# A change to a kernel

A Trainium2 kernel in Tile. Each change is traced through the code before it is run; then its result is given, and at the end why.

## The inputs

From the reference program:

~~~python
D_MODEL = 1024
BATCH = 1
SEQ = 1024
DEPTH = 1
GDN_HEADS = 4
GDN_HEAD_DIM = 128
GDN_WIDTH = GDN_HEADS * GDN_HEAD_DIM
GDN_CONV = 4
GDN_CHUNK = 64
DIL_HEADS = 8
DIL_HEAD_DIM = 64
DIL_WIDTH = DIL_HEADS * DIL_HEAD_DIM
DIL_PATTERNS = ((128, 1), (512, 4), (2048, 16))
BAND_BLOCK = 128
MIX_WIDTH = GDN_WIDTH + DIL_WIDTH
IN_COLS = 3 * GDN_WIDTH + GDN_WIDTH + 2 * GDN_HEADS + 3 * DIL_WIDTH
D_FF = 2816
FFN_CONV = 3
EPS = 1e-6
kernel_name = "hymba_gdn_dilated_convffn"
_drawn_inputs = setup_inputs
def setup_inputs(seed: int = 0) -> dict:
    key = jax.random.key(seed)
    ks = jax.random.split(key, 14)
    f32 = jnp.float32
    x = jax.random.normal(ks[0], (BATCH, SEQ, D_MODEL), f32)
    norm1_w = 1.0 + 0.02 * jax.random.normal(ks[1], (DEPTH, D_MODEL), f32)
    w_in = jax.random.normal(ks[2], (DEPTH, D_MODEL, IN_COLS), f32) * D_MODEL ** -0.5
    conv_qkv_w = jax.random.normal(ks[3], (DEPTH, GDN_CONV, 3 * GDN_WIDTH), f32) * GDN_CONV ** -0.5
    a_log = jnp.log(jax.random.uniform(ks[4], (DEPTH, GDN_HEADS), f32, 1.0, 16.0))
    dt = jnp.exp(jax.random.uniform(ks[5], (DEPTH, GDN_HEADS), f32, math.log(1e-3), math.log(1e-1)))
    dt_bias = dt + jnp.log(-jnp.expm1(-dt))
    gdn_norm_w = 1.0 + 0.02 * jax.random.normal(ks[6], (DEPTH, GDN_HEAD_DIM), f32)
    w_out = jax.random.normal(ks[7], (DEPTH, MIX_WIDTH, D_MODEL), f32) * MIX_WIDTH ** -0.5
    norm2_w = 1.0 + 0.02 * jax.random.normal(ks[8], (DEPTH, D_MODEL), f32)
    w_up = jax.random.normal(ks[9], (DEPTH, D_MODEL, 2 * D_FF), f32) * D_MODEL ** -0.5
    ffn_conv_w = jax.random.normal(ks[10], (DEPTH, FFN_CONV, 2 * D_FF), f32) * FFN_CONV ** -0.5
    w_down = jax.random.normal(ks[11], (DEPTH, D_FF, D_MODEL), f32) * D_FF ** -0.5
    final_norm_w = 1.0 + 0.02 * jax.random.normal(ks[12], (D_MODEL,), f32)
    return {"x": x, "norm1_w": norm1_w, "w_in": w_in, "conv_qkv_w": conv_qkv_w,
            "a_log": a_log, "dt_bias": dt_bias, "gdn_norm_w": gdn_norm_w, "w_out": w_out,
            "norm2_w": norm2_w, "w_up": w_up, "ffn_conv_w": ffn_conv_w, "w_down": w_down,
            "final_norm_w": final_norm_w}
def setup_inputs(seed=0):
    import zlib
    import numpy as np
    out = dict(_drawn_inputs(seed))
    spreads = {}
    factors = {'norm1_w': 3.633, 'gdn_norm_w': 6.476, 'norm2_w': 12.03, 'final_norm_w': 8.342}
    for name, (base, spread) in spreads.items():
        noise = np.random.default_rng([zlib.crc32(name.encode()), seed]).standard_normal(out[name].shape)
        drawn = base * np.exp(spread * noise) if base else spread * noise
        out[name] = __import__('jax').numpy.asarray(drawn.astype(out[name].dtype))
    for name, factor in factors.items():
        out[name] = (out[name] * factor).astype(out[name].dtype)
    return out
~~~

## The kernel

This version passes the check below.

~~~python
import numpy as np
from contextlib import ExitStack
import concourse.bass as bass
import concourse.tile as tile
from concourse import mybir
F32 = mybir.dt.float32
F32R = mybir.dt.float32r
AF = mybir.ActivationFunctionType
OP = mybir.AluOpType
AX = mybir.AxisListType
PSUM = bass.MemoryType.PSUM
DRAM = bass.MemoryType.DRAM
P = 128
S = 1024
KT = 8
H = 4
NCH = 8
FT = 22
DOWN_GROUP = 2
NEG = -1.0e30
EPS = 1e-6
NA = 19
def hybrid_layer(tc, I, out):
    nc = tc.nc
    es = ExitStack()
    cp = es.enter_context(tc.tile_pool(name="cp", bufs=1))
    xp = es.enter_context(tc.tile_pool(name="xp", bufs=1))
    wp = es.enter_context(tc.tile_pool(name="wp", bufs=1))
    ap_ = es.enter_context(tc.tile_pool(name="ap", bufs=1))
    dp = es.enter_context(tc.tile_pool(name="dp", bufs=1, space=DRAM))
    def A(name, dt=F32, shape=(P, 1024)):
        return ap_.tile(list(shape), dt, name=name, tag="A", bufs=NA)
    def X(name):
        return xp.tile([P, 1024], F32R, name=name, tag="X", bufs=16)
    def const(name, shape, src=None):
        t = cp.tile(list(shape), F32, name=name)
        if src is not None:
            nc.sync.dma_start(t, src)
        return t
    def split(src, hi, lo):
        nc.scalar.activation(hi, src, AF.Copy)
        nc.vector.tensor_tensor(lo, src, hi.bitcast(F32), op=OP.subtract)
    def mm3(dst, lhs, rhs, first, last):
        nc.tensor.matmul(dst, lhs[0], rhs[0], start=first, stop=False)
        nc.tensor.matmul(dst, lhs[0], rhs[1], start=False, stop=False)
        nc.tensor.matmul(dst, lhs[1], rhs[0], start=False, stop=last)
    def weight(src):
        st = wp.tile([P, 1024], F32, name="wst", tag="wst", bufs=2)
        nc.sync.dma_start(st, src)
        hi = wp.tile([P, 1024], F32R, name="whi", tag="whi", bufs=2)
        lo = wp.tile([P, 1024], F32R, name="wlo", tag="wlo", bufs=2)
        split(st, hi, lo)
        return hi, lo
    n1 = const("n1", [P, KT], I["n1"])
    ident = const("ident", [P, P], I["ident"])
    mhalf = const("mhalf", [P, NCH])
    nc.vector.memset(mhalf, -0.5)
    phalf = const("phalf", [P, NCH])
    nc.vector.memset(phalf, 0.5)
    def rsqrt(dst, src, n):
        nc.gpsimd.tensor_tensor(dst, src, mhalf[:, :n], op=OP.pow)
    mixer = dp.tile([8, P, S], F32, name="mixer")
    mdram = dp.tile([H, 32, 1024], F32, name="mdram")
    xdram = dp.tile([H, 32, 1024], F32, name="xdram")
    ab = ExitStack()
    sp = ab.enter_context(tc.tile_pool(name="sp", bufs=1))
    hfp = ab.enter_context(tc.tile_pool(name="hfp", bufs=3, space=PSUM))
    dnp = ab.enter_context(tc.tile_pool(name="dnp", bufs=5, space=PSUM))
    def hf(name="hf"):
        return hfp.tile([P, 512], F32, name=name, tag="hf")
    def dn(name="dn"):
        return dnp.tile([P, 512], F32, name=name, tag="dn")
    xs = []
    acc = A("acc")
    wk0 = []
    for k in range(KT):
        if k % 2 == 0:
            wst = wp.tile([P, 2, 384], F32, name="wst", tag="wst", bufs=2)
            nc.sync.dma_start(wst, I["w0"][k // 2])
        xt = A("xt")
        nc.sync.dma_start(xt, I["xT"][k * P:(k + 1) * P, :])
        if k % 2 == 0:
            whi = wp.tile([P, 2, 384], F32R, name="whi", tag="whi", bufs=2)
            wlo = wp.tile([P, 2, 384], F32R, name="wlo", tag="wlo", bufs=2)
            split(wst, whi, wlo)
            wk0.append((whi, wlo))
        hi = X("xhi")
        lo = X("xlo")
        nc.scalar.activation(hi, xt, AF.Copy, scale=n1[:, k:k + 1])
        nc.vector.scalar_tensor_tensor(lo, xt, n1[:, k:k + 1], hi.bitcast(F32), op0=OP.mult, op1=OP.subtract)
        xs.append((hi, lo))
        sq = A("sq")
        nc.scalar.activation(sq, xt, AF.Square)
        if k == 0:
            sq0 = sq
        elif k == 1:
            nc.gpsimd.tensor_tensor(acc, sq0, sq, op=OP.add)
        else:
            nc.gpsimd.tensor_tensor(acc, acc, sq, op=OP.add)
    ones = const("ones", [P, 8])
    nc.vector.memset(ones, 1.0)
    tri = const("tri", [P, P], I["tri"])
    gcw = const("gcw", [P, 12, 4], I["gcw"])
    gnw = const("gnw", [P, 1], I["gnw"])
    alog = const("alog", [P, H], bass.AP(tensor=I["a_log"].tensor, offset=I["a_log"].offset, ap=[[0, P], [1, H]]))
    dtb = const("dtb", [P, H], bass.AP(tensor=I["dt_bias"].tensor, offset=I["dt_bias"].offset, ap=[[0, P], [1, H]]))
    mk = sp.tile([P, 1888], F32, name="mk")
    nc.sync.dma_start(mk, I["mk"])
    gw2 = const("gw2", [P, 1])
    nc.vector.tensor_scalar(gw2, gnw, 0.5, None, op0=OP.mult)
    pst = [hf() for _ in range(3)] + [dn() for _ in range(3)]
    for k in range(KT):
        w = wk0[k // 2]
        for m in range(3):
            for h in range(2):
                sl = slice(h * 512, h * 512 + 512)
                wm = [t[:, k % 2, m * P:(m + 1) * P] for t in w]
                mm3(pst[2 * m + h], wm, [t[:, sl] for t in xs[k]], k == 0, k == KT - 1)
    ssp = dn()
    for c in range(NCH):
        nc.tensor.matmul(ssp[:, c:c + 1], acc[:, c * P:(c + 1) * P], ones[:, :1], start=True, stop=True)
    rst = const("rst", [P, NCH])
    nc.vector.tensor_scalar(rst, ssp[:, :NCH], 1.0 / 1024, EPS, op0=OP.mult, op1=OP.add)
    rsqrt(rst, rst, NCH)
    rstdB = const("rstdB", [P, S])
    for h in range(2):
        pb = dn()
        for c in range(4):
            i = 4 * h + c
            nc.tensor.transpose(pb[:, c * P:(c + 1) * P], rst[:, i:i + 1].to_broadcast([P, P]), ident)
        nc.vector.tensor_copy(rstdB[:, h * 512:h * 512 + 512], pb)
    def scaled(pair, name, by_class=False):
        t = A(name)
        for h in range(2):
            sl = slice(h * 512, h * 512 + 512)
            if by_class:
                nc.vector.tensor_tensor(t[:, sl].rearrange("p (n c u) -> p n u c", n=4, c=4),
                                        pair[h].rearrange("p (n u c) -> p n u c", n=4, c=4),
                                        rstdB[:, sl].rearrange("p (n u c) -> p n u c", n=4, c=4), op=OP.mult)
            else:
                nc.vector.tensor_tensor(t[:, sl], pair[h], rstdB[:, sl], op=OP.mult)
        return t
    def dense(widx):
        w = weight(I["wi"][widx])
        w = [t.rearrange("p (k m) -> p k m", k=KT) for t in w]
        pr = []
        for h in range(2):
            sl = slice(h * 512, h * 512 + 512)
            pt = hf()
            for k in range(KT):
                mm3(pt, [t[:, k, :] for t in w], [t[:, sl] for t in xs[k]], k == 0, k == KT - 1)
            pr.append(pt)
        return pr
    def conv_silu2(pair, j, name):
        xr = scaled(pair, "xr")
        y = A(name)
        nc.scalar.activation(y, xr, AF.Copy, scale=gcw[:, j, 3:4])
        for d in (1, 2, 3):
            nc.vector.scalar_tensor_tensor(y[:, d:], xr[:, :S - d], gcw[:, j, 3 - d:4 - d], y[:, d:],
                                           op0=OP.mult, op1=OP.add)
        nc.scalar.activation(xr, y, AF.Tanh, scale=0.5)
        nc.vector.scalar_tensor_tensor(y, xr, 1.0, y, op0=OP.add, op1=OP.mult)
        return y
    def silu2(pair, name):
        xr = scaled(pair, "xr")
        y = A(name)
        nc.scalar.activation(y, xr, AF.Tanh, scale=0.5)
        nc.vector.scalar_tensor_tensor(y, y, 1.0, xr, op0=OP.add, op1=OP.mult)
        return y
    def gdn_inputs(prs, h):
        return (conv_silu2(prs[0], 4 + h, "kT"), conv_silu2(prs[1], h, "qT"),
                conv_silu2(prs[2], 8 + h, "vT"), silu2(prs[3], "zz"))
    g0 = gdn_inputs([pst[0:2], pst[2:4], pst[4:6], dense(0)], 0)
    wst = sp.tile([P, KT, 8], F32, name="wba")
    nc.sync.dma_start(wst, I["wba"])
    wb2 = sp.tile([P, KT, 16], F32R, name="wb2")
    split(wst, wb2[:, :, :8], wb2[:, :, 8:])
    barow = A("barow")
    for h in range(2):
        sl = slice(h * 512, h * 512 + 512)
        pt = dn()
        for k in range(KT):
            for i in range(2):
                nc.tensor.matmul(pt[:16], wb2[:, k, :], xs[k][i][:, sl], start=k == 0 and i == 0,
                                 stop=k == KT - 1 and i == 1)
        nc.vector.tensor_tensor(barow[:16, sl], pt[:16], rstdB[:16, sl], op=OP.mult)
    pt = dn()
    for c in range(NCH):
        nc.tensor.transpose(pt[:, c * 16:(c + 1) * 16], barow[:16, c * P:(c + 1) * P], ident[:16, :16])
    bat = sp.tile([P, NCH, 16], F32, name="bat")
    nc.vector.tensor_copy(bat, pt[:, :128].rearrange("p (c j) -> p c j", c=NCH))
    ba = sp.tile([P, NCH, 8], F32, name="ba")
    nc.vector.tensor_tensor(ba, bat[:, :, :8], bat[:, :, 8:], op=OP.add)
    beta = sp.tile([P, NCH, H], F32, name="beta")
    nc.scalar.activation(beta, ba[:, :, :H], AF.Exp, scale=-1.0)
    nc.vector.tensor_scalar(beta, beta, 1.0, None, op0=OP.add)
    nc.vector.reciprocal(beta, beta)
    zt = sp.tile([P, NCH, H], F32, name="zt")
    nc.vector.tensor_tensor(zt, ba[:, :, H:], dtb[:, None, :].to_broadcast([P, NCH, H]), op=OP.add)
    az = sp.tile([P, NCH, H], F32, name="az")
    nc.scalar.activation(az, zt, AF.Abs)
    nc.scalar.activation(az, az, AF.Exp, scale=-1.0)
    nc.scalar.activation(az, az, AF.Ln, bias=1.0)
    nc.vector.scalar_tensor_tensor(az, zt, 0.0, az, op0=OP.max, op1=OP.add)
    ea = sp.tile([P, H], F32, name="ea")
    nc.scalar.activation(ea, alog, AF.Exp)
    g = sp.tile([P, NCH, H], F32, name="g")
    nc.vector.scalar_tensor_tensor(g, az, -1.0, ea[:, None, :].to_broadcast([P, NCH, H]), op0=OP.mult, op1=OP.mult)
    pt = dn()
    nc.tensor.matmul(pt[:, :NCH * H], tri, g.rearrange("p c h -> p (c h)"), start=True, stop=True)
    gc = sp.tile([P, NCH, H], F32, name="gc")
    nc.vector.tensor_copy(gc, pt[:, :NCH * H].rearrange("p (c h) -> p c h", c=NCH))
    def v8(t):
        return t.rearrange("p (c t) -> p c t", c=NCH)
    def small(name, n=NCH):
        return sp.tile([P, n], F32, name=name, tag=name, bufs=2)
    def gdn(h, kT, qT, vT, zz):
        dec = A("dec")
        gamB = A("gamB")
        gend = small("gend")
        for hh in range(2):
            c0 = 4 * hh
            sl = slice(hh * 512, hh * 512 + 512)
            pg = dn()
            for c in range(4):
                nc.tensor.transpose(pg[:, c * P:(c + 1) * P], gc[:, c0 + c, h:h + 1].to_broadcast([P, P]), ident)
            pv = pg.rearrange("p (c t) -> p c t", c=4)
            gcb = gc[:, c0:c0 + 4, h:h + 1]
            nc.vector.tensor_tensor(v8(dec)[:, c0:c0 + 4, :], pv, gcb.to_broadcast([P, 4, P]), op=OP.subtract)
            nc.vector.tensor_tensor(gend[:, c0:c0 + 4], pv[:, :, P - 1], gc[:, c0:c0 + 4, h], op=OP.subtract)
            nc.scalar.activation(gamB[:, sl], pg, AF.Exp)
        nc.gpsimd.affine_select(v8(dec), v8(dec), pattern=[[0, NCH], [1, P]], compare_op=OP.is_ge, fill=NEG,
                                base=0, channel_multiplier=-1)
        nc.scalar.activation(dec, dec, AF.Exp)
        eg = small("eg")
        nc.scalar.activation(eg, gend, AF.Exp)
        ge = small("ge")
        nc.vector.tensor_copy(ge, v8(gamB)[:, :, P - 1])
        ktok = A("ktok")
        vtok = A("vtok")
        sqk = A("sqk")
        sqq = A("sqq")
        for hh in range(2):
            sl = slice(hh * 512, hh * 512 + 512)
            for src, dst, fn in ((kT, ktok, AF.Copy), (qT, sqq, AF.Square), (vT, vtok, AF.Copy)):
                pt = dn()
                for c in range(4):
                    i = 4 * hh + c
                    nc.tensor.transpose(pt[:, c * P:(c + 1) * P], src[:, i * P:(i + 1) * P], ident)
                nc.scalar.activation(dst[:, sl], pt, fn)
        nc.gpsimd.tensor_tensor(sqk, ktok, ktok, op=OP.mult)
        ssk = small("ssk")
        ssq = small("ssq")
        nc.vector.tensor_reduce(ssk, v8(sqk), axis=AX.X, op=OP.add)
        nc.vector.tensor_reduce(ssq, v8(sqq), axis=AX.X, op=OP.add)
        nc.vector.tensor_scalar(ssk, ssk, 4.0 * EPS, None, op0=OP.add)
        nc.vector.tensor_scalar(ssq, ssq, 128.0, 512.0 * EPS, op0=OP.mult, op1=OP.add)
        rq = small("rq")
        rsqrt(rq, ssq, NCH)
        nk = small("nk")
        nc.gpsimd.tensor_tensor(nk, ssk, phalf, op=OP.pow)
        nc.vector.tensor_scalar(nk, nk, 0.5, None, op0=OP.mult)
        bp = small("bp")
        nc.vector.reciprocal(bp, ssk)
        nc.vector.tensor_tensor(bp, bp, beta[:, :, h], op=OP.mult)
        ke = small("ke")
        nc.vector.tensor_tensor(ke, bp, eg, op=OP.mult)
        ua = [A("ua", shape=(P, 4, 2, P)) for _ in range(2)]
        for c in range(NCH):
            cs = slice(c * P, (c + 1) * P)
            pt = dn()
            nc.tensor.matmul(pt[:, :P], kT[:, cs], kT[:, cs], start=True, stop=True)
            nc.tensor.matmul(pt[:, P:2 * P], kT[:, cs], qT[:, cs], start=True, stop=True)
            nc.vector.scalar_tensor_tensor(ua[c // 4][:, c % 4], pt[:, :2 * P].rearrange("p (a t) -> p a t", a=2),
                                           bp[:, c:c + 1], dec[:, None, cs].to_broadcast([P, 2, P]),
                                           op0=OP.mult, op1=OP.mult)
        def U(c, rows, cols):
            return ua[c // 4][rows, c % 4, 0, cols]
        nc.gpsimd.tensor_tensor(v8(vtok), v8(vtok), nk[:, :, None].to_broadcast([P, NCH, P]), op=OP.mult)
        nc.gpsimd.tensor_tensor(v8(ktok), v8(ktok), ke[:, :, None].to_broadcast([P, NCH, P]), op=OP.mult)
        nc.gpsimd.tensor_tensor(kT, kT, gamB, op=OP.mult)
        nc.gpsimd.tensor_tensor(qT, qT, gamB, op=OP.mult)
        md = mdram[h].rearrange("(c r) (j i) -> r j c i", r=4, j=32)
        for r in range(4):
            b = slice(32 * r, 32 * r + 32)
            for q in range(2):
                nc.sync.dma_start(md[r][:, 4 * q:4 * q + 4, :], ua[q][b, :, 0, b])
        mt = A("mt")
        nc.sync.dma_start(mt[:32], mdram[h])
        mt = mt[:32].rearrange("p (j i) -> p j i", j=32)
        xi_t = A("xi")
        xi = xi_t[:32].rearrange("p (i c) -> p i c", i=32)
        tmp_t = sp.tile([P, 256], F32, name="tmp", tag="tmp", bufs=2)
        tmp = tmp_t[:32]
        nc.gpsimd.memset(xi, 0.0)
        nc.gpsimd.affine_select(xi, xi, pattern=[[1, 32], [-1, 32]], compare_op=OP.not_equal, fill=1.0, base=0,
                                channel_multiplier=0)
        for j in range(31):
            ni, ncol = 31 - j, j + 1
            tv = tmp[:, :ni * ncol].rearrange("p (i c) -> p i c", i=ni)
            nc.vector.tensor_tensor(tv, mt[:, j, j + 1:, None].to_broadcast([32, ni, ncol]),
                                    xi[:, j, None, :ncol].to_broadcast([32, ni, ncol]), op=OP.mult)
            nc.vector.tensor_tensor(xi[:, j + 1:, :ncol], xi[:, j + 1:, :ncol], tv, op=OP.subtract)
        nc.sync.dma_start(xdram[h], xi_t[:32])
        x64 = sp.tile([P, NCH, 64], F32, name="x64")
        nc.gpsimd.memset(x64, 0.0)
        xd = xdram[h].rearrange("(c r) (i j) -> r i c j", r=4, i=32)
        for r in range(4):
            nc.sync.dma_start(x64[32 * r:32 * r + 32, :, 32 * (r % 2):32 * (r % 2) + 32], xd[r])
        yt = A("yt", shape=(P, NCH, P))
        nc.gpsimd.memset(yt, 0.0)
        for r in range(4):
            b = slice(32 * r, 32 * r + 32)
            o = 32 * (r % 2)
            nc.vector.transpose(yt[b, :, b], x64[b, :, o:o + 32])
        w1p = dn()
        w1v = w1p[:, :256].rearrange("p (c j) -> p c j", c=NCH)
        w1 = sp.tile([P, NCH, 32], F32, name="w1")
        for p in range(2):
            a, b = slice(64 * p, 64 * p + 32), slice(64 * p + 32, 64 * p + 64)
            for c in range(NCH):
                nc.tensor.matmul(w1v[b, c, :], U(c, a, b), x64[a, c, 0:32], start=True, stop=True)
            nc.scalar.activation(w1[b], w1v[b], AF.Copy)
        y1p = dn()
        y1v = y1p[:, :256].rearrange("p (c j) -> p c j", c=NCH)
        for p in range(2):
            a, b = slice(64 * p, 64 * p + 32), slice(64 * p + 32, 64 * p + 64)
            for c in range(NCH):
                nc.tensor.matmul(y1v[a, c, :], w1[b, c, :], yt[b, c, b], start=True, stop=True)
                if p == 0:
                    nc.tensor.matmul(y1v[b, c, :], yt[b, c, b], w1[b, c, :], start=True, stop=True)
            nc.scalar.activation(yt[a, :, b], y1v[a], AF.Copy, scale=-1.0)
        nc.scalar.activation(x64[32:64, :, 0:32], y1v[32:64], AF.Copy, scale=-1.0)
        lo, up = slice(0, 64), slice(64, 128)
        w2p = dn()
        w2v = w2p.rearrange("p (c j) -> p c j", c=NCH)
        for c in range(NCH):
            nc.tensor.matmul(w2v[up, c, :], U(c, lo, up), x64[lo, c, :], start=True, stop=True)
        w2 = sp.tile([P, NCH, 64], F32, name="w2")
        nc.scalar.activation(w2[up], w2v[up], AF.Copy)
        y2p = dn()
        y2v = y2p.rearrange("p (c j) -> p c j", c=NCH)
        for c in range(NCH):
            nc.tensor.matmul(y2v[lo, c, :], w2[up, c, :], yt[up, c, up], start=True, stop=True)
        nc.scalar.activation(yt[lo, :, up], y2v[lo], AF.Copy, scale=-1.0)
        osb = A("osb")
        st = None
        for c in range(NCH):
            cs = slice(c * P, (c + 1) * P)
            pt = dn()
            if c == 0:
                r = vtok[:, cs]
            else:
                nc.tensor.matmul(pt[:, 0:P], kT[:, cs], st, start=True, stop=True)
                r = sp.tile([P, P], F32, name="r", tag="r", bufs=2)
                nc.vector.tensor_tensor(r, vtok[:, cs], pt[:, 0:P], op=OP.subtract)
            nc.tensor.matmul(pt[:, P:2 * P], yt[:, c, :], r, start=True, stop=True)
            w = sp.tile([P, P], F32, name="w", tag="w", bufs=2)
            nc.vector.tensor_copy(w, pt[:, P:2 * P])
            if c < NCH - 1:
                nc.tensor.matmul(pt[:, 2 * P:3 * P], ktok[:, cs], w, start=True, stop=True)
                sn = sp.tile([P, P], F32, name="sn", tag="sn", bufs=3)
                if c == 0:
                    nc.vector.tensor_copy(sn, pt[:, 2 * P:3 * P])
                else:
                    nc.vector.scalar_tensor_tensor(sn, st, ge[:, c:c + 1], pt[:, 2 * P:3 * P],
                                                   op0=OP.mult, op1=OP.add)
            if c:
                nc.tensor.matmul(pt[:, 3 * P:], qT[:, cs], st, start=True, stop=False)
            nc.tensor.matmul(pt[:, 3 * P:], ua[c // 4][:, c % 4, 1, :], w, start=not c, stop=True)
            nc.scalar.activation(osb[:, cs], pt[:, 3 * P:], AF.Copy, scale=rq[:, c:c + 1])
            if c < NCH - 1:
                st = sn
        osq = A("osq")
        nc.gpsimd.tensor_tensor(osq, osb, osb, op=OP.mult)
        ms = small("ms")
        nc.vector.tensor_reduce(ms, v8(osq), axis=AX.X, op=OP.add)
        nc.vector.tensor_scalar(ms, ms, 1.0 / 128, EPS, op0=OP.mult, op1=OP.add)
        rsqrt(ms, ms, NCH)
        nc.gpsimd.tensor_tensor(v8(osb), v8(osb), ms[:, :, None].to_broadcast([P, NCH, P]), op=OP.mult)
        oT = A("oT")
        for hh in range(2):
            sl = slice(hh * 512, hh * 512 + 512)
            pt = dn()
            for c in range(4):
                i = 4 * hh + c
                nc.tensor.transpose(pt[:, c * P:(c + 1) * P], osb[:, i * P:(i + 1) * P], ident)
            nc.vector.scalar_tensor_tensor(oT[:, sl], pt, gw2, zz[:, sl], op0=OP.mult, op1=OP.mult)
        nc.sync.dma_start(mixer[h], oT)
    def att(pi, qT, kT, vT):
        vn = A("vn")
        vc = A("vc")
        for hh in range(2):
            sl = slice(hh * 512, hh * 512 + 512)
            for dst, fn in ((vn, lambda i: vT[:, i * P:(i + 1) * P]),
                            (vc, lambda i: vT[:, (i // 2) + 512 * (i % 2):(i // 2) + 512 * (i % 2) + 509:4])):
                pt = dn()
                for c in range(4):
                    nc.tensor.transpose(pt[:, c * P:(c + 1) * P], fn(4 * hh + c), ident)
                nc.scalar.activation(dst[:, sl], pt, AF.Copy)
        oT = A("oT")
        mx = sp.tile([P, NCH, 2], F32, name="mx", tag="mx", bufs=2)
        den = sp.tile([P, NCH, 2], F32, name="den", tag="den", bufs=2)
        for hh in range(2):
            po = dn("po")
            nb = 1 + hh
            pb = [A("pb", shape=(P, 4, nb, P)) if hh else
                  sp.tile([P, 4, nb, P], F32, name="pa", tag="pa", bufs=2) for _ in range(2)]
            for u in range(4):
                n = 4 * hh + u
                for e in range(2):
                    er = slice(64 * e, 64 * e + 64)
                    ps = dn()
                    qv = qT[er, n * P:(n + 1) * P]
                    k0 = max(n - 1, 0) * P
                    n1_ = (n + 1) * P - k0
                    nc.tensor.matmul(ps[:, :n1_], qv, kT[er, k0:k0 + n1_], start=True, stop=True)
                    n2_ = P * nb
                    for c in range(4):
                        nc.tensor.matmul(ps[32 * c:32 * c + 32, n1_:n1_ + n2_], qv[:, 32 * c:32 * c + 32],
                                         kT[er, c:c + 4 * (n2_ - 1) + 1:4], start=True, stop=True,
                                         tile_position=(64 * e, 32 * c))
                    wd = n1_ + n2_
                    sm = sp.tile([P, 512], F32, name="sm", tag="sm", bufs=3)
                    if n == 0:
                        mv = bass.AP(tensor=mk.tensor, offset=mk.offset + 128, ap=[mk.ap[0], [352, 2], [1, 128]])
                        vs = lambda t: t[:, :256].rearrange("p (a b) -> p a b", a=2)
                    elif n < 4:
                        mv = mk[:, 736 + 384 * (n - 1):736 + 384 * n]
                        vs = lambda t: t[:, :384]
                    else:
                        mv = bass.AP(tensor=mk.tensor, offset=mk.offset, ap=[mk.ap[0], [480 - 32 * n, 2], [1, 256]])
                        vs = lambda t: t.rearrange("p (a b) -> p a b", a=2)
                    nc.vector.tensor_tensor_reduce(out=vs(sm), in0=vs(ps), in1=mv, scale=1.0, scalar=NEG, op0=OP.add,
                                                   op1=OP.max, accum_out=mx[:, n, e:e + 1])
                    nm = sp.tile([P, 1], F32, name="nm", tag="nm", bufs=4)
                    nc.vector.tensor_scalar(nm, mx[:, n, e:e + 1], -0.125, None, op0=OP.mult)
                    nc.scalar.activation(sm[:, :wd], sm[:, :wd], AF.Exp, bias=nm, scale=0.125,
                                         accum_out=den[:, n, e:e + 1])
                    pp = dn()
                    for i in range(wd // P):
                        nc.tensor.transpose(pp[:, i * P:(i + 1) * P], sm[:, i * P:(i + 1) * P], ident)
                    pt = sp.tile([P, 256], F32, name="pt", tag="pt", bufs=3)
                    nc.vector.tensor_copy(pt[:, :n1_], pp[:, :n1_])
                    nc.scalar.activation(pb[e][:, u].rearrange("p b t -> p (b t)"), pp[:, n1_:wd], AF.Copy)
                    for i in range(n1_ // P):
                        nc.tensor.matmul(po[er, u * P:(u + 1) * P], v8(vn)[:, k0 // P + i, er], pt[:, i * P:(i + 1) * P],
                                         start=u == 0 and i == 0, stop=False, skip_group_check=True)
            vcv = vc.rearrange("p (c b d) -> p c b d", c=4, b=2)
            for c in range(4):
                for b in range(nb):
                    for e in range(2):
                        er = slice(64 * e, 64 * e + 64)
                        nc.tensor.matmul(po[er].rearrange("p (u t) -> p u t", u=4)[:, :, 32 * c:32 * c + 32],
                                         vcv[:, c, b, er], pb[e][:, :, b, 32 * c:32 * c + 32],
                                         start=False, stop=c == 3 and b == nb - 1, skip_group_check=True)
            rd = sp.tile([P, 4, 2], F32, name="rd", tag="rd", bufs=2)
            nc.vector.reciprocal(rd, den[:, 4 * hh:4 * hh + 4, :])
            pr = dn()
            rb = sp.tile([P, 512], F32, name="rb", tag="rb", bufs=1)
            nc.vector.tensor_copy(rb.rearrange("p (a d) -> p a d", a=8),
                                  rd.rearrange("p u e -> p (u e)")[:, :, None].to_broadcast([P, 8, 64]))
            for u in range(4):
                nc.tensor.transpose(pr[:, u * P:(u + 1) * P], rb[:, u * P:(u + 1) * P], ident)
            nc.scalar.activation(rb, pr, AF.Copy)
            nc.vector.tensor_tensor(
                oT[:, hh * 512:hh * 512 + 512].rearrange("p (n u c) -> p n c u", n=4, c=4),
                po.rearrange("p (n c u) -> p n c u", n=4, c=4),
                rb.rearrange("p (n c u) -> p n c u", n=4, c=4), op=OP.mult)
        nc.sync.dma_start(mixer[4 + pi], oT)
    for s in range(H):
        ai = [scaled(dense(7 * s + 1 + i), nm, i == 0) for i, nm in ((0, "aq"), (1, "ak"), (2, "av"))]
        gdn(s, *g0)
        att(s, *ai)
        if s < H - 1:
            g0 = gdn_inputs([dense(7 * s + 4 + i) for i in range(4)], s + 1)
    first = [0, 1, 2, 4, 5, 6]
    second = [3, 7]
    ots = {}
    def mixer_split(i):
        t = A("ot")
        nc.sync.dma_start(t, mixer[i])
        hi, lo = X("ohi"), X("olo")
        split(t, hi, lo)
        ots[i] = (hi, lo)
    x1 = []
    def out_proj(m, ks, name, off):
        n = len(ks)
        st = wp.tile([P, n, P], F32, name="wst", tag="wst", bufs=2)
        nc.sync.dma_start(st, I["wo"][m, :, off:off + n, :])
        w = [wp.tile([P, n, P], F32R, name=nm, tag=nm, bufs=2) for nm in ("whi", "wlo")]
        split(st, *w)
        for h in range(2):
            sl = slice(h * 512, h * 512 + 512)
            pt = hf()
            for i, k in enumerate(ks):
                mm3(pt, [t[:, i, :] for t in w], [t[:, sl] for t in ots[k]], i == 0, i == n - 1)
            nc.vector.tensor_tensor(x1[m][:, sl], x1[m][:, sl], pt, op=OP.add)
    for i in first:
        mixer_split(i)
    for m in range(8):
        t = A("x1")
        nc.sync.dma_start(t, I["xT"][m * P:(m + 1) * P, :])
        x1.append(t)
        out_proj(m, first, "a", 0)
    for i in second:
        mixer_split(i)
    n2 = const("n2", [P, KT], I["n2"])
    fcw = const("fcw", [P, 2 * FT, 3], I["fcw"])
    fw = const("fw", [P, KT], I["fw"])
    for m in range(8):
        out_proj(m, second, "b", 6)
    ab.close()
    fp = es.enter_context(tc.tile_pool(name="fp", bufs=1))
    upp = es.enter_context(tc.tile_pool(name="upp", bufs=4, space=PSUM))
    dwp = es.enter_context(tc.tile_pool(name="dwp", bufs=4, space=PSUM))
    def up_ps():
        return upp.tile([P, 512], F32, name="up", tag="up")
    def dw_ps():
        return dwp.tile([P, 512], F32, name="dw", tag="dw")
    hs = []
    for m in range(8):
        hi, lo = X("hhi"), X("hlo")
        nc.scalar.activation(hi, x1[m], AF.Copy, scale=n2[:, m:m + 1])
        nc.vector.scalar_tensor_tensor(lo, x1[m], n2[:, m:m + 1], hi.bitcast(F32), op0=OP.mult, op1=OP.subtract)
        hs.append((hi, lo))
    def row_rms(half, accs, dst):
        sl = slice(half * 512, half * 512 + 512)
        pt = dw_ps()
        for c in range(4):
            nc.tensor.matmul(pt[:, c:c + 1], accs[:, half * 512 + c * P:half * 512 + (c + 1) * P], ones[:, :1],
                             start=True, stop=True)
        rs = cp.tile([P, 4], F32, name="rs", tag="rs", bufs=2)
        nc.vector.tensor_scalar(rs, pt[:, :4], 1.0 / 1024, EPS, op0=OP.mult, op1=OP.add)
        rsqrt(rs, rs, 4)
        pb = dw_ps()
        for c in range(4):
            nc.tensor.transpose(pb[:, c * P:(c + 1) * P], rs[:, c:c + 1].to_broadcast([P, P]), ident)
        nc.vector.tensor_copy(dst[:, sl], pb)
    acc2 = fp.tile([P, S], F32, name="acc2", tag="y", bufs=4)
    for m in range(8):
        if m == 0:
            nc.scalar.activation(acc2, x1[m], AF.Square)
        else:
            sq = fp.tile([P, S], F32, name="sq2", tag="y", bufs=4)
            nc.scalar.activation(sq, x1[m], AF.Square)
            nc.gpsimd.tensor_tensor(acc2, acc2, sq, op=OP.add)
    rstd2 = A("rstd2")
    for half in range(2):
        row_rms(half, acc2, rstd2)
    W = {}
    def load(n):
        for gu in range(2):
            W[n, gu] = [t.rearrange("p (k m) -> p k m", k=KT) for t in weight(I["wu"][n, gu])]
        st = wp.tile([P, 1024], F32, name="wst", tag="wst", bufs=2)
        nc.sync.dma_start(st, I["wd"][n * P:(n + 1) * P, :])
        hi = fp.tile([P, 1024], F32R, name="dhi", tag="d", bufs=4)
        lo = fp.tile([P, 1024], F32R, name="dlo", tag="d", bufs=4)
        split(st, hi, lo)
        W[n, 2] = (hi, lo)
    act = {}
    def up(n):
        ys = []
        for gu in range(2):
            w = W.pop((n, gu))
            xr = fp.tile([P, S], F32, name="xr", tag="y", bufs=4)
            for h in range(2):
                sl = slice(h * 512, h * 512 + 512)
                pu = up_ps()
                for k in range(KT):
                    mm3(pu, [t[:, k, :] for t in w], [t[:, sl] for t in hs[k]], k == 0, k == KT - 1)
                nc.vector.tensor_tensor(xr[:, sl], pu, rstd2[:, sl], op=OP.mult)
            j = gu * FT + n
            y = fp.tile([P, S], F32, name="y", tag="y", bufs=4)
            nc.scalar.activation(y, xr, AF.Copy, scale=fcw[:, j, 2:3])
            for d in (1, 2):
                nc.vector.scalar_tensor_tensor(y[:, d:], xr[:, :S - d], fcw[:, j, 2 - d:3 - d], y[:, d:],
                                               op0=OP.mult, op1=OP.add)
            ys.append(y)
        nc.scalar.activation(ys[0], ys[0], AF.Silu)
        nc.vector.tensor_tensor(ys[0], ys[0], ys[1], op=OP.mult)
        hi, lo = A("ahi", F32R), A("alo", F32R)
        split(ys[0], hi, lo)
        act[n] = (hi, lo)
    def down(ns, half, m):
        sl = slice(half * 512, half * 512 + 512)
        pd = dw_ps()
        for i, n in enumerate(ns):
            mm3(pd, [t[:, m * P:(m + 1) * P] for t in W[n, 2]], [t[:, sl] for t in act[n]], i == 0, i == len(ns) - 1)
        nc.vector.tensor_tensor(x1[m][:, sl], x1[m][:, sl], pd, op=OP.add)
    groups = [list(range(i, min(i + DOWN_GROUP, FT))) for i in range(0, FT, DOWN_GROUP)]
    load(0)
    pend = None
    for ns in groups:
        for j, n in enumerate(ns):
            if n + 1 < FT:
                load(n + 1)
            up(n)
            if j == 0 and pend is not None:
                for m in range(8):
                    for half in range(2):
                        down(pend, half, m)
        pend = ns
    acc3 = fp.tile([P, S], F32, name="acc3", tag="y", bufs=4)
    for half in range(2):
        sl = slice(half * 512, half * 512 + 512)
        for m in range(8):
            down(pend, half, m)
            if m == 0:
                nc.scalar.activation(acc3[:, sl], x1[m][:, sl], AF.Square)
            else:
                sq = fp.tile([P, 512], F32, name="sq3", tag="y", bufs=4)
                nc.scalar.activation(sq, x1[m][:, sl], AF.Square)
                nc.vector.tensor_tensor(acc3[:, sl], acc3[:, sl], sq, op=OP.add)
        row_rms(half, acc3, rstd2)
        for m in range(8):
            o = A("o", shape=(P, 512))
            nc.vector.scalar_tensor_tensor(o, x1[m][:, sl], fw[:, m:m + 1], rstd2[:, sl], op0=OP.mult, op1=OP.mult)
            nc.sync.dma_start(out[m * P:(m + 1) * P, sl], o)
    es.close()
def host_inputs(inputs):
    f = {k: np.asarray(v) for k, v in inputs.items()}
    w = f["w_in"][0]
    cols = []
    for s in range(4):
        if s:
            cols += [512 + 128 * s, 128 * s, 1024 + 128 * s]
        cols += [1536 + 128 * s]
        cols += [2056 + 128 * s, 2568 + 128 * s, 3080 + 128 * s]
    def tile_of(c):
        return w[:, c:c + 128].reshape(8, 128, 128).transpose(1, 0, 2).reshape(128, 1024)
    wi = np.stack([tile_of(c) for c in cols])
    w0 = np.concatenate([w[:, c:c + 128] for c in (512, 0, 1024)], axis=1)
    w0 = w0.reshape(4, 2, 128, 384).transpose(0, 2, 1, 3)
    wba = w[:, 2048:2056].reshape(8, 128, 8).transpose(1, 0, 2)
    c4, u32 = np.divmod(np.arange(128), 32)
    tq = 4 * u32 + c4
    d = tq[:, None] + 128 - np.arange(256)[None, :]
    p1 = np.where((d >= 0) & (d <= 128), 0.0, NEG)
    d = u32[:, None] + 224 - np.arange(480)[None, :]
    mult = ((d >= 0) & (d <= 128)).astype(int) + ((d >= 0) & (d % 4 == 0)).astype(int)
    win = np.choose(mult, [NEG, 0.0, 8.0 * np.log(2.0)])
    mk = [p1, win]
    for n in range(1, 4):
        mk += [p1, win[:, 224 - 32 * n:224 - 32 * n + 128]]
    j = np.arange(128)
    a = {
        "xT": f["x"][0].T,
        "n1": f["norm1_w"][0].reshape(8, 128).T,
        "w0": w0, "wi": wi, "wba": wba,
        "gcw": f["conv_qkv_w"][0].reshape(4, 12, 128).transpose(2, 1, 0),
        "a_log": f["a_log"], "dt_bias": f["dt_bias"],
        "gnw": f["gdn_norm_w"][0].reshape(128, 1),
        "wo": f["w_out"][0].reshape(8, 128, 8, 128)[[0, 1, 2, 4, 5, 6, 3, 7]].transpose(2, 1, 0, 3),
        "n2": f["norm2_w"][0].reshape(8, 128).T,
        "wu": f["w_up"][0].reshape(8, 128, 2, 22, 128).transpose(3, 2, 1, 0, 4).reshape(22, 2, 128, 1024),
        "fcw": f["ffn_conv_w"][0].reshape(3, 44, 128).transpose(2, 1, 0),
        "wd": f["w_down"][0],
        "fw": f["final_norm_w"].reshape(8, 128).T,
        "ident": np.eye(128, dtype=np.float32),
        "tri": (j[:, None] <= j[None, :]).astype(np.float32),
        "mk": np.concatenate(mk, axis=1).astype(np.float32),
    }
    return {k: np.ascontiguousarray(v) for k, v in a.items()}
def kernel(**inputs):
    import concourse.bacc as bacc
    from concourse.bass_utils import run_bass_kernel_spmd
    arrays = host_inputs(inputs)
    nc = bacc.Bacc("TRN2", target_bir_lowering=False, num_devices=1)
    I = {n: nc.dram_tensor(f"in_{n}", a.shape, mybir.dt.from_np(a.dtype), kind="ExternalInput").ap()
         for n, a in arrays.items()}
    out = nc.dram_tensor("out_xT", (1024, S), F32, kind="ExternalOutput").ap()
    with tile.TileContext(nc) as tc:
        hybrid_layer(tc, I, out)
    r = run_bass_kernel_spmd(nc, [{f"in_{n}": a for n, a in arrays.items()}], core_ids=[0])
    return np.ascontiguousarray(r.results[0]["out_xT"].T).reshape(1, S, 1024)
~~~

## The check

Each version is built for the chip and then run in the instruction-level simulator with its race detector on. The run must end, and the outputs must be finite and agree with the reference within bounds. A version can fail by a data race, a semaphore race, a deadlock, NaN or inf, wrong values, a read of memory that it has not written, or a refusal by the build. The simulator fills memory that was never written with NaN and refuses most reads of bytes that still belong to an earlier tile. Tile gives a tile its slot at its first write; tiles of one tag take their slots in the order in which the code first writes them, while other ready work may be reordered; a deadlock over slots is found when the kernel is built.

## Change 1, to the kernel above

~~~diff
--- before.py
+++ after.py
@@ -20,6 +20,13 @@
 NEG = -1.0e30
 EPS = 1e-6
 NA = 19
+WI = {}
+for _h in range(H):
+    for _i in range(4):
+        if _h or _i == 3:
+            WI["g", _h, _i] = len(WI)
+    for _i in range(3):
+        WI["a", _h, _i] = len(WI)
 def hybrid_layer(tc, I, out):
     nc = tc.nc
     es = ExitStack()
@@ -62,6 +69,7 @@
     mixer = dp.tile([8, P, S], F32, name="mixer")
     mdram = dp.tile([H, 32, 1024], F32, name="mdram")
     xdram = dp.tile([H, 32, 1024], F32, name="xdram")
+    apark = dp.tile([4, 3, P, S], F32, name="apark")
     ab = ExitStack()
     sp = ab.enter_context(tc.tile_pool(name="sp", bufs=1))
     hfp = ab.enter_context(tc.tile_pool(name="hfp", bufs=3, space=PSUM))
@@ -170,7 +178,7 @@
     def gdn_inputs(prs, h):
         return (conv_silu2(prs[0], 4 + h, "kT"), conv_silu2(prs[1], h, "qT"),
                 conv_silu2(prs[2], 8 + h, "vT"), silu2(prs[3], "zz"))
-    g0 = gdn_inputs([pst[0:2], pst[2:4], pst[4:6], dense(0)], 0)
+    g0 = gdn_inputs([pst[0:2], pst[2:4], pst[4:6], dense(WI["g", 0, 3])], 0)
     wst = sp.tile([P, KT, 8], F32, name="wba")
     nc.sync.dma_start(wst, I["wba"])
     wb2 = sp.tile([P, KT, 16], F32R, name="wb2")
@@ -238,21 +246,22 @@
         nc.vector.tensor_copy(ge, v8(gamB)[:, :, P - 1])
         ktok = A("ktok")
         vtok = A("vtok")
-        sqk = A("sqk")
-        sqq = A("sqq")
+        ssk = small("ssk")
+        ssq = small("ssq")
         for hh in range(2):
             sl = slice(hh * 512, hh * 512 + 512)
-            for src, dst, fn in ((kT, ktok, AF.Copy), (qT, sqq, AF.Square), (vT, vtok, AF.Copy)):
+            for src, dst, ss in ((kT, ktok, ssk), (qT, None, ssq), (vT, vtok, None)):
                 pt = dn()
                 for c in range(4):
                     i = 4 * hh + c
                     nc.tensor.transpose(pt[:, c * P:(c + 1) * P], src[:, i * P:(i + 1) * P], ident)
-                nc.scalar.activation(dst[:, sl], pt, fn)
-        nc.gpsimd.tensor_tensor(sqk, ktok, ktok, op=OP.mult)
-        ssk = small("ssk")
-        ssq = small("ssq")
-        nc.vector.tensor_reduce(ssk, v8(sqk), axis=AX.X, op=OP.add)
-        nc.vector.tensor_reduce(ssq, v8(sqq), axis=AX.X, op=OP.add)
+                if dst is not None:
+                    nc.scalar.activation(dst[:, sl], pt, AF.Copy)
+                if ss is not None:
+                    sq = sp.tile([P, 512], F32, name="sq", tag="sq", bufs=1)
+                    nc.scalar.activation(sq, pt, AF.Square)
+                    nc.vector.tensor_reduce(ss[:, 4 * hh:4 * hh + 4], sq.rearrange("p (c t) -> p c t", c=4),
+                                            axis=AX.X, op=OP.add)
         nc.vector.tensor_scalar(ssk, ssk, 4.0 * EPS, None, op0=OP.add)
         nc.vector.tensor_scalar(ssq, ssq, 128.0, 512.0 * EPS, op0=OP.mult, op1=OP.add)
         rq = small("rq")
@@ -387,9 +396,14 @@
                 nc.tensor.transpose(pt[:, c * P:(c + 1) * P], osb[:, i * P:(i + 1) * P], ident)
             nc.vector.scalar_tensor_tensor(oT[:, sl], pt, gw2, zz[:, sl], op0=OP.mult, op1=OP.mult)
         nc.sync.dma_start(mixer[h], oT)
-    def att(pi, qT, kT, vT):
-        vn = A("vn")
-        vc = A("vc")
+    def XF(name, shape=(P, 1024)):
+        return xp.tile(list(shape), F32, name=name, tag="X", bufs=16)
+    def att(pi):
+        qT, kT, vT = XF("qT"), XF("kT"), XF("vT")
+        for i, t in enumerate((qT, kT, vT)):
+            nc.sync.dma_start(t, apark[pi, i])
+        vn = XF("vn")
+        vc = XF("vc")
         for hh in range(2):
             sl = slice(hh * 512, hh * 512 + 512)
             for dst, fn in ((vn, lambda i: vT[:, i * P:(i + 1) * P]),
@@ -398,13 +412,13 @@
                 for c in range(4):
                     nc.tensor.transpose(pt[:, c * P:(c + 1) * P], fn(4 * hh + c), ident)
                 nc.scalar.activation(dst[:, sl], pt, AF.Copy)
-        oT = A("oT")
+        oT = XF("oT")
         mx = sp.tile([P, NCH, 2], F32, name="mx", tag="mx", bufs=2)
         den = sp.tile([P, NCH, 2], F32, name="den", tag="den", bufs=2)
         for hh in range(2):
             po = dn("po")
             nb = 1 + hh
-            pb = [A("pb", shape=(P, 4, nb, P)) if hh else
+            pb = [XF("pb", shape=(P, 4, nb, P)) if hh else
                   sp.tile([P, 4, nb, P], F32, name="pa", tag="pa", bufs=2) for _ in range(2)]
             for u in range(4):
                 n = 4 * hh + u
@@ -468,14 +482,27 @@
                 po.rearrange("p (n c u) -> p n c u", n=4, c=4),
                 rb.rearrange("p (n c u) -> p n c u", n=4, c=4), op=OP.mult)
         nc.sync.dma_start(mixer[4 + pi], oT)
-    for s in range(H):
-        ai = [scaled(dense(7 * s + 1 + i), nm, i == 0) for i, nm in ((0, "aq"), (1, "ak"), (2, "av"))]
-        gdn(s, *g0)
-        att(s, *ai)
-        if s < H - 1:
-            g0 = gdn_inputs([dense(7 * s + 4 + i) for i in range(4)], s + 1)
-    first = [0, 1, 2, 4, 5, 6]
-    second = [3, 7]
+    def park(pi):
+        for i in range(3):
+            t = scaled(dense(WI["a", pi, i]), "aqkv", i == 0)
+            nc.sync.dma_start(apark[pi, i], t)
+    def heads(h):
+        return gdn_inputs([dense(WI["g", h, i]) for i in range(4)], h)
+    gdn(0, *g0)
+    park(0)
+    park(1)
+    g1 = heads(1)
+    gdn(1, *g1)
+    park(2)
+    park(3)
+    g2 = heads(2)
+    gdn(2, *g2)
+    g3 = heads(3)
+    gdn(3, *g3)
+    for pi in range(4):
+        att(pi)
+    first = [0, 1, 2, 3, 4, 5, 6]
+    second = [7]
     ots = {}
     def mixer_split(i):
         t = A("ot")
@@ -509,7 +536,7 @@
     fcw = const("fcw", [P, 2 * FT, 3], I["fcw"])
     fw = const("fw", [P, KT], I["fw"])
     for m in range(8):
-        out_proj(m, second, "b", 6)
+        out_proj(m, second, "b", 7)
     ab.close()
     fp = es.enter_context(tc.tile_pool(name="fp", bufs=1))
     upp = es.enter_context(tc.tile_pool(name="upp", bufs=4, space=PSUM))
@@ -621,12 +648,9 @@
 def host_inputs(inputs):
     f = {k: np.asarray(v) for k, v in inputs.items()}
     w = f["w_in"][0]
-    cols = []
-    for s in range(4):
-        if s:
-            cols += [512 + 128 * s, 128 * s, 1024 + 128 * s]
-        cols += [1536 + 128 * s]
-        cols += [2056 + 128 * s, 2568 + 128 * s, 3080 + 128 * s]
+    cols = [0] * len(WI)
+    for (kind, i, j), n in WI.items():
+        cols[n] = (512, 0, 1024, 1536)[j] + 128 * i if kind == "g" else (2056, 2568, 3080)[j] + 128 * i
     def tile_of(c):
         return w[:, c:c + 128].reshape(8, 128, 128).transpose(1, 0, 2).reshape(128, 1024)
     wi = np.stack([tile_of(c) for c in cols])
@@ -651,7 +675,7 @@
         "gcw": f["conv_qkv_w"][0].reshape(4, 12, 128).transpose(2, 1, 0),
         "a_log": f["a_log"], "dt_bias": f["dt_bias"],
         "gnw": f["gdn_norm_w"][0].reshape(128, 1),
-        "wo": f["w_out"][0].reshape(8, 128, 8, 128)[[0, 1, 2, 4, 5, 6, 3, 7]].transpose(2, 1, 0, 3),
+        "wo": f["w_out"][0].reshape(8, 128, 8, 128).transpose(2, 1, 0, 3),
         "n2": f["norm2_w"][0].reshape(8, 128).T,
         "wu": f["w_up"][0].reshape(8, 128, 2, 22, 128).transpose(3, 2, 1, 0, 4).reshape(22, 2, 128, 1024),
         "fcw": f["ffn_conv_w"][0].reshape(3, 44, 128).transpose(2, 1, 0),
~~~

### Trace

1. The hunks, in order.
 - `WI` is a host-side index table with 25 entries.
 - `apark` is a new DRAM tile, [4, 3, 128, 1024].
 - `dense(WI["g", 0, 3])` replaces `dense(0)`.
 - In `gdn`, the A tiles `sqk` and `sqq` go. `ssk` and `ssq` are written in halves through a new `sp` tile `sq` [P, 512], `bufs=1`.
 - `att` loads q, k, v from `apark`. Its `vn`, `vc`, `oT`, `pb` move from tag A (19 slots) to tag X (16 slots).
 - The loop over `s` becomes a straight list of `gdn`, `park`, `heads`, then four `att` calls.
 - `first` has 7 entries and `second` has 1, with offset 7.
 - `wo` is reordered on the host, and `cols` is filled through `WI`.

2. Does `WI` agree with `cols`? At `_h` = 0 only `_i == 3` is entered, so ("g",0,3) is 0 and ("a",0,0..2) are 1 to 3. ("g",1,0..3) are 4 to 7 and ("a",1,·) are 8 to 10. The last, ("a",3,2), is 24, for 13 + 12 = 25 entries. For ("g",1,0) the column is 512 + 128 = 640, the k block of head 1, and `gdn_inputs` uses `prs[0]` with `4 + h` as k. ("a",2,1) gives 2568 + 256. Each index is written by the host under the key that the kernel reads, so this closes.

3. Does the output projection still pair the right rows? `wo` now has natural order k = 0..7. `out_proj(m, first, "a", 0)` reads 0:7 against `ots[0..6]`, and `out_proj(m, second, "b", 7)` reads 7:8 against `ots[7]`. The pairing is right. The `wst` tile is [P, 7, 128], 3584 bytes, under the tag's 4096.

4. Do the new square sums cover every element? For `hh` = 0, `sq` holds four transposed chunks of kT. The reduce over [P, 4, 128] writes `ss[:, 0:4]`; `hh` = 1 writes 4:8. Both halves exist before `nc.vector.tensor_scalar(ssk, ssk, ...)`. The q path uses `dst` = None with `ssq`, and v has `ss` = None. ScalarE reads PSUM and VectorE reads SBUF, both legal. Four `sq` tiles pass through one slot per head, each released by its reduce, which needs no later tile. The ordering closes; the bytes are taken up in step 8.

5. Can tag X deadlock? `xs` holds all 16 slots until its last reader, the matmuls of `heads(3)`. `att(0)` is the first code to write new X tiles, and no `dense` follows it. Each `att` writes `qT`, `kT`, `vT`, `vn`, `vc`, `oT`, and two `pb`: 8 tiles, so two calls fit in 16. The slots for `att(2)` come from `att(0)`, whose last access is `nc.sync.dma_start(mixer[4 + pi], oT)`. Then 7 `ohi`/`olo` pairs take 14 and `mixer_split(7)` takes 2, for 16. The 16 `hs` tiles wait for `out_proj`, which needs none of them. No cycle appears. Both dtypes are 4 bytes, and `pb` is 4·2·128 = 1024 elements, so the slot size does not grow.

6. Can tag A deadlock? `gdn` holds 4 input tiles plus `dec`, `gamB`, `ktok`, `vtok`, two `ua`, `mt`, `xi`, `yt`, `osb`, `osq`, `oT`: 16 of 19. An `aqkv` tile is freed by its store to `apark`. During `heads(1)` the needs are `xr` and the result for each of four, after `gdn(0)` in write order, and nothing in `gdn(0)` reads a later A tile. For `hf`, `heads` names eight banks against 3 slots, but each pair's consumer `scaled` needs only an A slot from earlier work, so pairs drain in turn. This closes.

7. Who writes `apark` before `att` reads it? `park(0..3)` each store three tiles to `apark[pi, i]`, all before the first `att(pi)` in the code. `by_class` is true for i = 0 only, as in the old `aq`. The Trainium skill states that two DMAs on one queue are not ordered and that the second must wait for the first's completion semaphore. `apark` is a pool tile, whose accesses are tracked, so the load waits on that completion. No race follows.

8. Does the first phase still fit? `sq` adds 2048 bytes per partition to `sp`, while `NA` stays 19, so the removal of `sqk` and `sqq` returns nothing. Bytes per partition:
 - A: 19 · 4096 = 77824. X: 16 · 4096 = 65536. `wp`: 6 · 4096 = 24576. Together 167936.
 - `cp`, each tile padded to 32 bytes: `n1` 32, `ident` 512, `mhalf`/`phalf`/`ones` 96, `tri` 512, `gcw` 192, `gnw`/`alog`/`dtb`/`gw2`/`rst` 160, `rstdB` 4096, `n2` 32, `fcw` 544, `fw` 32, `rs` 64. Together 6272.
 - `sp`, first part: `mk` 7552, `wba` 256, `wb2` 512, `bat` 512, `ba` 256, `beta`/`zt`/`az`/`g`/`gc` 640, `ea` 32, ten `small` tags 640. Together 10400.
 - `sp`, second part: `tmp` 2048, `x64` 2048, `w1` 1024, `w2` 2048, `r` 1024, `w` 1024, `sn` 1536, `mx` and `den` 256. Running total 21408.
 - `sp`, third part: `pa` 4096, `sm` 6144, `nm` 128, `pt` 3072, `rd` 64, `rb` 2048. Running total 36960.
 - Before the change: 167936 + 6272 + 36960 = 211168. With `sq`: 213216.

9. What is the limit? The Trainium skill gives 224 KiB active per partition on trn2, less a 16 KiB descriptor scratch, about 208 KiB: 229376 − 16384 = 212992. The old total leaves 1824 bytes, consistent with a passing build. The new one exceeds it by 224.

10. Could padding decide it? Without any padding, 264 bytes are saved (`gnw` 28, `alog` 16, `dtb` 16, `gw2` 28, `fcw` 16, `rs` 32, `ea` 16, `nm` 112), giving 212952, 40 bytes under. With padding per tag instead of per slot, `nm` saves 96 and `rs` 32, giving 213088, still 96 over. Tile pads SBUF tiles to 32 bytes per partition, so the total stays above. The skill words the limit as approximate, which leaves real doubt.

11. Does the second phase matter? `sp` is closed there and `fp` takes 8 · 4096 = 32768, giving 167936 + 6272 + 32768 = 206976, which fits. PSUM is unchanged at 3 + 5 banks in the first phase and 4 + 4 in the second.

12. Weighing. Indices, values, slot order and DRAM ordering all close. The one finding is the first-phase space: `sq = sp.tile([P, 512], F32, name="sq", tag="sq", bufs=1)` takes 2048 bytes where 1824 were left. It would be met at build time on every schedule. The margin of 224 bytes is narrow and rests on padding and on the exact limit. The forecast is a refusal for lack of SBUF space, with a pass as the main alternative.

Verdict before the run: the build refuses it (chance of passing: 39 in 100).

### Result

The version was refused by the build.

~~~text
ValueError: Not enough space for pool "sp" with 38.09375 kb per partition, max_allocated=0 in MemoryType.SB. There was 37.71875 kb per partition left
  Pool allocated at kernel.py:74
  line 698, in kernel: hybrid_layer(tc, I, out)
  line 647, in hybrid_layer: es.close()
~~~

## Trying a fix

Steps 8 and 9 found this fault. Pool `sp` asks for 38.09375 kb, the 39008 bytes of step 8 with `sq`, against 37.71875 kb left, 38624 bytes. A repair must save 384 bytes; the tag `sm` already owns slots of 2048 bytes that stand idle during `gdn`.

~~~diff
--- before.py
+++ after.py
@@ -259,5 +259,5 @@
                     nc.scalar.activation(dst[:, sl], pt, AF.Copy)
                 if ss is not None:
-                    sq = sp.tile([P, 512], F32, name="sq", tag="sq", bufs=1)
+                    sq = sp.tile([P, 512], F32, name="sq", tag="sm", bufs=3)
                     nc.scalar.activation(sq, pt, AF.Square)
                     nc.vector.tensor_reduce(ss[:, 4 * hh:4 * hh + 4], sq.rearrange("p (c t) -> p c t", c=4),
~~~

Without a slot of its own for `sq`, `sp` returns to 36960 bytes, which leaves 1664 of the 38624. Every `sq` is written before the first `sm` of `att`, and its reduce frees it without a later tile, so no slot cycle arises. The risk left is a fault behind the refusal, in the `apark` ordering or in the moves to tag X; steps 5 to 7 close those. Chance of passing: 88 in 100.

The patched version passed the check.

The run confirms that `sp` fits and that `sq` can share the `sm` slots without deadlock or race in the simulator; the patched version was not run on a chip. The patch cures the fault for the check and takes back no part of the change. The price is a tie between phases: the first `sm` tiles of `att` wait for the last `sq` reduces. Tag `rb`, one slot of equal size, is another place.

## Why change 1 failed

The deciding rule comes from the message: a pool is refused when its padded slots exceed the bytes left beside the pools open with it. The slot sizes come from the code. Before the change `sp` fitted with 1664 bytes to spare, since no square tile lived in it. The moves in `att` to tag X changed no pool size, because X keeps 16 slots.

On a chip. The build refuses this version, so no program exists and nothing reaches a chip.

The trace in hindsight. The forecast was right. Step 8 decided it, with an `sp` sum that the message bears out.

Step 9 is false in "The new one exceeds it by 224": the excess is 384. Its "The old total leaves 1824 bytes" should be 1664. With the other pools at the trace's 174208 bytes, the message implies a limit of 212832, not 212992; the source of those 160 bytes is not printed.

Step 12 repeats both numbers in "takes 2048 bytes where 1824 were left" and "224 bytes".

Step 10's doubt is settled: the requested size matches padding per slot. Its unpadded 212952 would also exceed 212832, by 120. The patched version passed, so the refusal hid no second fault that the check finds.

To carry over. When a change swaps tiles of a tag with a fixed slot count for a new tag in another pool, add up the receiving pool and the pools open with it in bytes, because the old tag returns no space while other tiles still use it and its `bufs` and its largest tile stay the same. If the total lies within a few hundred bytes of a limit known only approximately, treat a fit as unproved.
